# A change to a kernel

A Trainium2 kernel in Tile for eight cores. Each change is traced through the code before it is run; then its result is given, and at the end why.

## The inputs

From the reference program:

~~~python
D_MODEL = 1024
BATCH = 1
SEQ = 256
DEPTH = 2
GRID_W = 64
CTX_LEN = 256
QBLOCK = 128
ROPE_THETA = 10000.0
NORM_EPS = 1e-6
N_MOD = 6
MIX_WIDTH = D_MODEL
HEAD_DIM = 64
GQA_HEADS = 8
GQA_KV_HEADS = 2
GQA_GROUP = GQA_HEADS // GQA_KV_HEADS
GQA_WIDTH = GQA_HEADS * HEAD_DIM
DIFF_HEADS = 4
DIFF_QK_DIM = HEAD_DIM // 2
DIFF_V_DIM = HEAD_DIM
DIFF_WIDTH = DIFF_HEADS * DIFF_V_DIM
MLA_HEADS = 4
MLA_Q_RANK = 192
MLA_KV_RANK = 128
MLA_NOPE_DIM = 64
MLA_ROPE_DIM = 32
MLA_V_DIM = 64
MLA_WIDTH = MLA_HEADS * MLA_V_DIM
IN_SPLITS = (GQA_HEADS * HEAD_DIM, GQA_KV_HEADS * HEAD_DIM, GQA_KV_HEADS * HEAD_DIM,
             DIFF_HEADS * 2 * DIFF_QK_DIM, DIFF_HEADS * 2 * DIFF_QK_DIM, DIFF_HEADS * DIFF_V_DIM,
             MLA_Q_RANK, MLA_KV_RANK, MLA_ROPE_DIM)
IN_WIDTH = sum(IN_SPLITS)
D_FF_DENSE = 2816
N_EXPERTS = 8
TOP_K = 2
D_FF_EXPERT = 1792
kernel_name = "hybrid_diffusion_prefix_block"
~~~

The reference program's inputs, by name, type and shape, before any split over the cores:

~~~text
x: bfloat16 [1, 256, 1024]
c: bfloat16 [1, 1024]
ctx: bfloat16 [1, 256, 1024]
c_ctx: bfloat16 [1024]
w_mod: bfloat16 [2, 1024, 6144]
b_mod: bfloat16 [2, 6144]
g_attn: bfloat16 [2, 1024]
g_ffn: bfloat16 [2, 1024]
w_in: bfloat16 [2, 1024, 1888]
w_out: bfloat16 [2, 1024, 1024]
gqa_gq: bfloat16 [2, 64]
gqa_gk: bfloat16 [2, 64]
diff_lq1: bfloat16 [2, 32]
diff_lk1: bfloat16 [2, 32]
diff_lq2: bfloat16 [2, 32]
diff_lk2: bfloat16 [2, 32]
diff_gsub: bfloat16 [2, 64]
mla_gcq: bfloat16 [2, 192]
mla_gckv: bfloat16 [2, 128]
mla_wuq: bfloat16 [2, 192, 384]
mla_wukv: bfloat16 [2, 128, 512]
ffn_w_in: bfloat16 [1, 1024, 5632]
ffn_w_out: bfloat16 [1, 2816, 1024]
moe_router: bfloat16 [1, 1024, 8]
moe_w_in: bfloat16 [1, 8, 1024, 3584]
moe_w_out: bfloat16 [1, 8, 1792, 1024]
g_final: bfloat16 [1024]
~~~

## The kernel

This version passes the check below. Parts that the changes do not touch are left out, as marked.

~~~python
import ml_dtypes
import math
import numpy as np
import concourse.bass as bass
from concourse import mybir
F32 = mybir.dt.float32
F16 = mybir.dt.float16
B16 = mybir.dt.bfloat16
ALU = mybir.AluOpType
ACTF = mybir.ActivationFunctionType
AX = mybir.AxisListType
GROUPS = [list(range(8))]
# ... lines 13 to 44 left out
def _rope_tabs():
# ... lines 46 to 49 left out
    for n, dim in enumerate((64, 32)):
# ... lines 51 to 57 left out
        for R in range(8):
            sl = slice(R * 32, R * 32 + 32)
# ... lines 60 to 62 left out
def kernel(tc, ins, outs):
    nc = tc.nc
    V, A, G, T, S = nc.vector, nc.scalar, nc.gpsimd, nc.tensor, nc.sync
# ... lines 66 to 78 left out
    pidv = V.partition_id()
    SWAP = [i ^ 1 for i in range(32)]
    st = ExitStack()
    with st:
        cp = st.enter_context(tc.sbuf_pool(name="cp", bufs=1))
        wp = st.enter_context(tc.sbuf_pool(name="wp", bufs=1))
        ap_ = st.enter_context(tc.sbuf_pool(name="act", bufs=1))
        a2 = st.enter_context(tc.sbuf_pool(name="act2", bufs=2))
        pp = st.enter_context(tc.psum_pool(name="pp", bufs=2))
        def ps(tag):
            return pp.tile([128, 512], F32, name="p" + tag, tag=tag)
        def ps16(tag):
            return pp.tile([128, 1024], F16, name="q" + tag, tag=tag)
# ... lines 92 to 103 left out
        S.dma_start(out=cvec[:, 0:1], in_=ins["c"][:, :].rearrange("o p -> p o"))
        A.dma_start(out=cvec[:, 1:2], in_=ins["c_ctx"][:].unsqueeze(1))
        wmod = {0: wp.tile([128, 6144], B16, name="wmod", tag="wmod")}
        S.dma_start(out=wmod[0][:, 0:1024], in_=ins["w_mod"][0, :, 0:1024])
        A.dma_start(out=wmod[0][:, 1024:2048], in_=ins["w_mod"][0, :, 1024:2048])
        xin = cp.tile([64, 1024], B16, name="xin")
        S.dma_start(out=xin[0:32, :], in_=ins["x"][0, :, :])
        A.dma_start(out=xin[32:64, :], in_=ins["ctx"][0, :, :])
        cst = cp.tile([128, NC], B16, name="cst")
        S.dma_start(out=cst[:], in_=cdram[:, :])
        bst = cp.tile([112, 128], B16, name="bst")
        S.dma_start(out=bst[0:96, :], in_=ins["b_mod"][:, :].rearrange("l (t p) -> (l t) p", p=128))
        S.dma_start(out=bst[96:112, :], in_=ins["g_attn"][:, :].rearrange("l (t p) -> (l t) p", p=128))
        rope = cp.tile([128, 4, 32], F32, name="rope")
        S.dma_start(out=rope[:], in_=rdram[bass.ds(pid, 1), :, :].rearrange("o p (a b) -> (o p) a b", a=4))
        gst = cp.tile([12, 128], B16, name="gst")
        V.memset(gst[:], 0.0)
        G.dma_start(out=gst[0:2, :], in_=ins["mla_gcq"][:, 0:128])
        G.dma_start(out=gst[2:4, :], in_=ins["mla_gckv"][:, :])
        G.dma_start(out=gst[4:6, 0:64], in_=ins["mla_gcq"][:, 128:192])
        for i, k in enumerate(("gqa_gq", "gqa_gk", "diff_gsub")):
            G.dma_start(out=gst[6 + 2 * i:8 + 2 * i, :].rearrange("l (h d) -> l h d", h=2), in_=ins[k][:, :].unsqueeze(1).to_broadcast([2, 2, 64]))
        win = {}
        def load_win(l, gate=None):
            w = wp.tile([128, 8, 1888], B16, name="win", tag="win")
            src = ins["w_in"][l].rearrange("(k p) c -> p k c", p=128)
# ... lines 130 to 152 left out
        blk = cp.tile([128, 128], F32, name="blk")
# ... lines 154 to 156 left out
        o128 = cp.tile([128, 128], F32, name="o128")
# ... lines 158 to 166 left out
        def rsqrt(o, i):
            A.activation(o, i, ACTF.Ln, bias=epsc[:])
            A.activation(o, o, ACTF.Exp, scale=-0.5)
        mods = {l: cp.tile([128, 48, 2], F32, name="mods%d" % l) for l in (0, 1)}
        bgT = cp.tile([128, 112], F32, name="bgT")
        def mod_send(l, t0, t1):
            n = t1 - t0
            p = ps("pa")
            for t in range(t0, t1):
                T.matmul(p[:, (t - t0) * 4:(t - t0) * 4 + 4], lhsT=wmod[l][:, t * 128:(t + 1) * 128], rhs=scv[:].rearrange("p a b -> p (a b)"), start=True, stop=True)
            snd = ap_.tile([128, n, 2], F32, name="msnd", tag="msnd%d" % n)
            return snd, V.tensor_reduce(snd[:], p[:, 0:n * 4].rearrange("p (a v h) -> p a v h", v=2, h=2), AX.X, ALU.add)
# ... lines 179 to 183 left out
        def gather_all(*pairs):
            outs_ = []
            for src, tag in pairs:
                outs_.append(a2.tile([128, 8] + list(src.shape[1:]), src.dtype, name="ag_" + tag, tag=tag))
            with tc.collective(replica_groups=GROUPS, shared_outs=[o[:] for o in outs_], sems=len(outs_)) as cc:
                inc = [cc.remote_dma_broadcast_einops(o[:], p[0][:], remote_sem=s, repeat="R p a b -> S p R a b") for o, p, s in zip(outs_, pairs, cc.sems)]
                for o, i, s in zip(outs_, inc, cc.sems):
                    cc.wait_inc(s, i, acquire=[o[:]])
            return outs_
        def rms_scaled(n0, n):
            sq = a2.tile([128, 8, n], B16, name="sq", tag="ha" if n == 64 else "sq")
            A.activation(sq[:], xr[:, :, n0:n0 + n], ACTF.Square)
            p = ps("po")
# ... lines 197 to 205 left out
        def fill(p, n):
            for i in range(n):
                T.matmul(p[:, 0:448], lhsT=oneb[:], rhs=cst[:, 0:448], start=True, stop=True)
        def gain_scale(l, which, v):
            n = v.stop - v.start
            sc, g = (8, bgT[:, 96 + l * 8:104 + l * 8]) if which == "attn" else (32, gT[:, 12 + l * 8:20 + l * 8])
            t = cp.tile([128, 8, n], F32, name="gs%s%d%d" % (which, l, v.start))
            V.scalar_tensor_tensor(t[:], mods[l][:, sc:sc + 8, v], 1.0, g.unsqueeze(2).to_broadcast([128, 8, n]), ALU.add, ALU.mult)
            return t
        def rope_apply(t, P, n, tab, E=None):
            E = E or V
            sh = a2.tile([128, 4, 32], F32, name="rsh", tag="rsh", bufs=3)
            V.stream_shuffle(sh[0:P, 0:n, :], t, SWAP)
            c = rope[0:P, 2 * tab].unsqueeze(1).to_broadcast([P, n, 32])
            s = rope[0:P, 2 * tab + 1].unsqueeze(1).to_broadcast([P, n, 32])
# ... lines 221 to 315 stand in the diff
                pC, sqc = e["pC"], e["sqc"]
# ... lines 317 to 325 stand in the diff
                        cqf = ap_.tile([128, n], F32, name="cqf%d" % j, tag="cqf%d" % j)
                        V.scalar_tensor_tensor(cqf[0:P], pC[0:P, j * n:(j + 1) * n], g, rsc[0:P], ALU.mult, ALU.mult)
                        A.copy(cqh[0:P, j, 0], cqf[0:P])
                        V.tensor_tensor(cqh[0:P, j, 1], cqf[0:P], cqh[0:P, j, 0], ALU.subtract)
                    else:
                        V.scalar_tensor_tensor(cqh[0:P, j, 0], pC[0:P, j * n:(j + 1) * n], g, rsc[0:P], ALU.mult, ALU.mult)
            def qG():
                p = e["pD"] = ps("pt")
# ... lines 334 to 340 stand in the diff
                t = e["wkT"] = wp.tile([128, 2, 128], B16, name="wkT", tag="wkT")
                for hd in range(4):
                    T.transpose(p[(hd % 2) * 64:(hd % 2) * 64 + 64, (hd // 2) * 128:(hd // 2) * 128 + 128], wukv[:, hd * 128:hd * 128 + 64], identb)
                V.tensor_copy(t[:].rearrange("p a b -> p (a b)"), p[:, 0:256])
            def qU():
                cqh = e["cqh"]
                pu, pr = ps("pa"), ps("pa")
                for t in range(2):
                    for j, P in ((0, 128), (1, 64)):
                        for x in range(terms):
                            for b in range(2):
                                T.matmul(pu[b * 64:b * 64 + 64, t * n:(t + 1) * n],
                                         lhsT=wuq[0:P, j, (2 * t + b) * 96:(2 * t + b) * 96 + 64],
                                         rhs=cqh[0:P, j, x], start=(j == 0 and x == 0), stop=(j == 1 and x == terms - 1))
                for hd in range(4):
                    for j, P in ((0, 128), (1, 64)):
# ... lines 357 to 372 stand in the diff
                    for t in range(2):
                        for x in range(terms):
                            T.matmul(pq[:, t * n:(t + 1) * n], lhsT=e["wkT"][sl, t, :], rhs=e["qnh"][sl, t, x], start=(x == 0), stop=(x == terms - 1))
                    pq_ = pq[:, 0:2 * n].rearrange("p (t v b) -> p t v b", t=2, v=nv)
                    hi = qab[:, 0].rearrange("p v (t a) b -> p a t v b", a=2)[:, par]
                    A.copy(hi, pq_)
                    if terms == 2:
# ... lines 380 to 417 stand in the diff
            V.tensor_copy(cf[:], cvec[:])
            th = cp.tile([128, 2], F32, name="cth")
            A.activation(th[:], cf[:], ACTF.Exp, scale=-1.0)
            sf = cp.tile([128, 2], F32, name="csf")
            V.tensor_scalar(th[:], th[:], 1e30, 1.0, ALU.min, ALU.add)
            V.reciprocal(th[:], th[:])
            V.tensor_tensor(sf[:], cf[:], th[:], ALU.mult)
            scv = cp.tile([128, 2, 2], F16, name="scv")
            V.tensor_copy(scv[:, :, 0], sf[:])
            V.tensor_tensor(scv[:, :, 1], sf[:], scv[:, :, 0], ALU.subtract)
            identb, trib = C("ident"), C("tri")
            idh = cp.tile([128, 128], F16, name="idh")
            V.tensor_copy(idh[:], C("ident"))
# ... lines 431 to 444 left out
            gst2 = cp.tile([24, 128], B16, name="gst2")
            G.dma_start(out=gst2[0:16, :], in_=ins["g_ffn"][:, :].rearrange("l (t p) -> (l t) p", p=128))
            G.dma_start(out=gst2[16:24, :], in_=ins["g_final"][:].rearrange("(t p) -> t p", p=128))
# ... lines 448 to 450 left out
            pb = pp.tile([128, 1024], B16, name="pbT", tag="po")
            T.transpose(pb[:, 0:112], bst[:], identb[0:112, 0:112])
            V.tensor_copy(bgT[:], pb[:, 0:112])
            xr = cp.tile([128, 8, 64], F32, name="xr")
            px = pp.tile([128, 1024], B16, name="pxT", tag="po")
            for k in range(8):
                T.transpose(px[:, k * 64:(k + 1) * 64], xin[:, k * 128:(k + 1) * 128], identb[0:64, 0:64])
            V.tensor_copy(xr[:].rearrange("p a b -> p (a b)"), px[:, 0:512])
            rst0 = rms_scaled(0, 64)
            mod_sum(0, 0, 16, gather_all((m0["snd"], "yr"))[0])
# ... lines 461 to 473 stand in the diff
            gT = cp.tile([128, 36], F32, name="gT")
            V.tensor_copy(gT[:, 0:12], pg[:, 0:12])
            V.tensor_scalar(gT[:, 0:2], gT[:, 0:2], 96 ** -0.5, None, ALU.mult)
            V.tensor_scalar(gT[:, 4:6], gT[:, 4:6], 96 ** -0.5, None, ALU.mult)
            V.tensor_scalar(gT[:, 6:8], gT[:, 6:8], 0.125, None, ALU.mult)
            gcol = {}
            for l in range(2):
                li = 0.8 - 0.6 * math.exp(-0.3 * l)
                V.tensor_scalar(gT[:, 10 + l:11 + l], gT[:, 10 + l:11 + l], 1.0 - li, None, ALU.mult)
                for i, k in enumerate(("cqa", "ckv", "cqb", "q", "k", "sub")):
                    gcol[k + str(l)] = gT[:, 2 * i + l:2 * i + l + 1]
# ... lines 485 to 487 left out
            for i in range(2):
                V.tensor_tensor(lp[:, i], lamst[:, 2 * i], lamst[:, 2 * i + 1], ALU.mult)
            ls = cp.tile([128, 2, 2], F32, name="lams")
            V.tensor_reduce(ls[:], lp[:], AX.X, ALU.add)
            A.activation(ls[:], ls[:], ACTF.Exp)
            for l in range(2):
# ... lines 494 to 503 stand in the diff
            nk = N // 128
            oT = a2.tile([128, 8, 32], F16, name="oT", tag="oT")
# ... lines 506 to 512 stand in the diff
                def fS():
# ... lines 514 to 533 stand in the diff
                        first(i)
                    pe = e["pe"] = a2.tile([128, 512], F16, name="pe", tag="pe", bufs=3)
                    sm = e["sm"] = a2.tile([128, 1], F32, name="sm", tag="sm", bufs=4)
                    A.activation(pe[:, 0:N], sc[:, 0:N], ACTF.Exp, bias=nm[:], accum_out=sm[:])
                def fR():
                    rc = a2.tile([128, 1], F32, name="rc", tag="rc", bufs=4)
                    V.reciprocal(rc[:], e["sm"][:])
                    dg = e["dg"] = a2.tile([128, 128], F16, name="dg", tag="dg", bufs=3)
                    if u[0] == "d":
                        V.tensor_scalar(dg[:, 0:64], patdh[:], rc[:], sgn[:, l:l + 1], ALU.mult, ALU.mult)
                    else:
                        V.tensor_scalar(dg[:], idh[:], rc[:], None, ALU.mult)
                def fT():
                    pt = ps("pt")
                    for kt in range(nk):
                        b0 = (kt // 2) * 256
                        T.matmul(pt[:, kt * M:(kt + 1) * M], lhsT=e["pe"][:, b0 + kt % 2:b0 + 256:2], rhs=e["dg"][:, 0:M], start=True, stop=True)
                    ptb = e["ptb"] = a2.tile([128, 512], F16, name="ptb", tag="ptb")
                    A.copy(ptb[:, 0:nk * M], pt[:, 0:nk * M])
# ... lines 553 to 565 stand in the diff
                        for kt in range(nk):
                            T.matmul(po[:, 0:128], lhsT=vt(kt)[:, 384:512], rhs=ptb[:, kt * 128:(kt + 1) * 128], start=(kt == 0), stop=(kt == nk - 1))
                        oc = e["oc"] = a2.tile([128, 128], F16, name="oc", tag="oc")
                        V.tensor_copy(oc[:], po[:, 0:128])
                    else:
                        t = int(u[1])
                        if t == 0:
                            acc["d"] = ps("po")
                        for hh in range(2):
                            h = 2 * t + hh
                            for kt in range(nk):
                                T.matmul(acc["d"][hh * 64:hh * 64 + 64, t * 32:t * 32 + 32], lhsT=vt(kt)[:, 128 + h * 64:192 + h * 64],
                                         rhs=ptb[:, kt * 64 + hh * 32:kt * 64 + hh * 32 + 32], start=(kt == 0), stop=(kt == nk - 1))
                        if t == 1:
                            sq = e["sq"] = a2.tile([128, 64], F32, name="sqd", tag="sqd")
# ... lines 581 to 583 left out
                def fF():
                    if u == "m":
                        po = ps("pa")
# ... lines 587 to 591 left out
                        pss = ps("pa")
# ... lines 593 to 598 left out
        def pipeline(us, after=None):
            for i in range(len(us) + 4):
                for d, k in enumerate("SRTOF"):
                    if 0 <= i - d < len(us):
                        us[i - d][k]()
                if after and i in after:
                    after[i]()
        def residual(l, chunk, v, p):
            sl = slice(v * 32, v * 32 + 32)
            t = a2.tile([128, 8, 32], F32, name="rt", tag="rt")
            V.tensor_tensor(t[:], p, mods[l][:, chunk * 8:chunk * 8 + 8, v].unsqueeze(2).to_broadcast([128, 8, 32]), ALU.mult)
            V.tensor_tensor(xr[:, :, sl], xr[:, :, sl], t[:], ALU.add)
        def out_proj(l, v, oT, nfill=0):
            w = wout[l]
            p = ps("pa")
# ... lines 614 to 618 left out
        def a2a(ysend):
            yr = a2.tile([128, 8, 256], F16, name="yr", tag="yr")
            with tc.collective(replica_groups=GROUPS, shared_outs=[yr[:]], sems=1) as cc:
                inc = cc.remote_dma_broadcast_einops(yr[:], ysend[:], remote_sem=cc.sems[0], rearrange="R p S f -> S p R f")
                cc.wait_inc(cc.sems[0], inc, acquire=[yr[:]])
            return yr
        def sum8(yr, nfill=0):
            p = ps("pt")
            fill(p, nfill)
            for R in range(8):
                T.matmul(p[:, 0:256], lhsT=idh[:], rhs=yr[:, R], start=(R == 0), stop=(R == 7))
            return p[:, 0:256].rearrange("p (a b) -> p a b", a=8)
        def modulated(o, xh, l, sh, g, v):
            V.tensor_tensor(xh, xh, g.unsqueeze(2).to_broadcast([128, 8, 32]), ALU.mult)
            V.tensor_tensor(o, xh, mods[l][:, sh:sh + 8, v].unsqueeze(2).to_broadcast([128, 8, 32]), ALU.add)
        def ffn_norm(l, v):
            xh = rms_scaled(v * 32, 32)
            h2 = a2.tile([128, 8, 32], F16, name="h2", tag="h2")
            modulated(h2[:], xh[:], l, 24, gffn[l, v][:, :, 0], v)
            return h2
        def glu(g, u, o, M, n):
            tt = a2.tile([128, 256], F32, name="glt", tag="glt", bufs=3)
            t = tt[0:M, 0:n]
            A.activation(t, g, ACTF.Exp, scale=-1.0)
            V.tensor_scalar(t, t, 1e30, 1.0, ALU.min, ALU.add)
            A.activation(t, t, ACTF.Ln)
            A.activation(t, t, ACTF.Exp, scale=-1.0)
            V.tensor_tensor(t, g, t, ALU.mult)
# ... lines 647 to 653 stand in the diff
                    T.matmul(p[0:M, gu * 256:(gu + 1) * 256], lhsT=wf1[:, k, gu * 352 + m * 128:gu * 352 + m * 128 + M],
                             rhs=ha[:, :, k, :], start=(k == 0), stop=(k == 7))
            glu(p[0:M, 0:256], p[0:M, 256:512], ac[0:M, m], M, 256)
        def ffn_down(ac):
            ysend = a2.tile([128, 8, 8, 32], F16, name="ysend", tag="ysend")
            py = [ps("pa"), ps("pa"), ps("po"), ps("po")]
# ... lines 660 to 670 left out
        def load_ffn_and_later(gate):
# ... lines 672 to 680 left out
            wmod[1] = wp.tile([128, 6144], B16, name="wmod", tag="wmod")
# ... lines 682 to 687 left out
            wm1a = wp.tile([128, 8, 2, 896], B16, name="wm1a")
            for k in range(8):
                wdma(wm1a[:, k], srcw1[:, k, :, 0:896])
            wrt = cp.tile([128, 8, 8], B16, name="wrt")
            wdma(wrt[:], ins["moe_router"][0].rearrange("(k p) e -> p k e", p=128))
        wf1 = wf2 = wm1a = wrt = srcw1 = srcw2 = None
# ... lines 694 to 707 stand in the diff
                (ha[0],) = gather_all((ffn_norm(0, 0), "ha"))
            def mods0():
# ... lines 710 to 716 stand in the diff
            ac0 = a2.tile([128, 3, 256], F16, name="ac", tag="ac")
            for m in range(3):
                ffn_up(ha[0], m, ac0, 2 if m == 0 else 0)
            yr0 = a2a(ffn_down(ac0))
            ac1 = a2.tile([128, 3, 256], F16, name="ac", tag="ac")
            for m in range(2):
                ffn_up(ha[1], m, ac1)
            mod_sum(1, 0, 48, rcv1)
            g1 = gain_scale(1, "attn", slice(0, 2))
            gffn[1, 0] = gain_scale(1, "ffn", slice(0, 1))
            residual(0, 5, 0, sum8(yr0))
            ffn_up(ha[1], 2, ac1)
            xh = rms_scaled(0, 32)
            h1 = ap_.tile([128, 8, 1, 64], F16, name="h1", tag="h1")
# ... lines 731 to 747 stand in the diff
        for a, b in ((0, 256), (256, 512), (512, 896)):
            for g in range(2):
                wdma(wm1b[:, :, g, a:b], srcw1[:, :, g, 896 + a:896 + b], g1b[0])
        wm2 = {}
        k = 0
        for name, n in (("wmod", 6), ("wf1", 5), ("wf2", 3)):
            t = wp.tile([128, n, 1024], B16, name=name, tag=name)
            for j in range(0, n, 2):
                e = min(n, j + 2)
                wdma(t[:, j:e], srcw2[:, k + j:k + e, :])
            for j in range(n):
                wm2[k + j] = t[:, j]
            k += n
        h2 = ffn_norm(1, 0)
# ... lines 762 to 769 stand in the diff
        lg = ap_.tile([32, 8], F32, name="lg")
        V.tensor_copy(lg[:], plg[0:32, 0:8])
        top = ap_.tile([32, 8], F32, name="top")
        V.max(top[:], lg[:])
        nm1 = ap_.tile([32, 1], F32, name="nm1")
        V.tensor_scalar(nm1[:], top[:, 0:1], -1.0, None, ALU.mult)
        ex = ap_.tile([32, 8], F32, name="ex")
        A.activation(ex[:], lg[:], ACTF.Exp, bias=nm1[:])
        em = ap_.tile([32, 8], F32, name="em")
        V.scalar_tensor_tensor(em[:], lg[:], top[:, 1:2], ex[:], ALU.is_ge, ALU.mult)
# ... lines 780 to 797 stand in the diff
        V.tensor_tensor(mkb[:], mk[:, 0:1], mk[:, 1:2], ALU.add)
        ppos = ps("po")
        T.matmul(ppos[:, 0:1], lhsT=trib, rhs=mkb[:], start=True, stop=True)
        T.matmul(ppos[:, 1:2], lhsT=oneb[:], rhs=mkb[:], start=True, stop=True)
        pos = ap_.tile([128, 2], F32, name="pos")
        V.tensor_copy(pos[:, 0:1], ppos[:, 0:1])
        V.tensor_tensor(pos[:, 1:2], pos[:, 0:1], mk[:, 0:1], ALU.add)
        cnti = ap_.tile([1, 1], mybir.dt.int32, name="cnti")
        V.tensor_copy(cnti[:], ppos[0:1, 1:2])
        ysend = a2.tile([128, 8, 8, 32], F16, name="ysend", tag="ysend")
# ... lines 808 to 818 left out
                p = ps("pa")
# ... lines 820 to 833 left out
                p = ps("ps")
# ... lines 835 to 844 left out
                p = ps("pt")
# ... lines 846 to 849 left out
                p = ps("pa")
# ... lines 851 to 873 left out
        fa = ap_.tile([128, 2, 1024], B16, name="kg", tag="kg")
        with tc.collective(replica_groups=GROUPS, shared_outs=[fa[:]], sems=1) as cc:
            inc = cc.remote_dma_broadcast_einops(fa[:], fo[:], remote_sem=cc.sems[0], repeat="R (a b) f -> S (R a) b f", sizes={"b": 2})
            cc.wait_inc(cc.sems[0], inc, acquire=[fa[:]])
        S.dma_start(out=out[0].rearrange("(p b) d -> p b d", b=2), in_=fa[:])
~~~

## The check

Each version is built for the chip and then run in the instruction-level simulator with its race detector on. The run must end, and the outputs must be finite and agree with the reference within bounds. A version can fail by a data race, a semaphore race, a deadlock, NaN or inf, wrong values, a read of memory that it has not written, or a refusal by the build. The simulator fills memory that was never written with NaN and refuses most reads of bytes that still belong to an earlier tile. Tile gives a tile its slot at its first write; tiles of one tag take their slots in the order in which the code first writes them, while other ready work may be reordered; a deadlock over slots is found when the kernel is built.

## Change 1, to the kernel above

~~~diff
--- before.py
+++ after.py
@@ -221,95 +221,116 @@
             E.tensor_tensor(t, t, c, ALU.mult)
             E.tensor_tensor(sh[0:P, 0:n, :], sh[0:P, 0:n, :], s, ALU.mult)
             E.tensor_tensor(t, t, sh[0:P, 0:n, :], ALU.add)
-        def proj(o, w, a, b, h, sl, terms, M0=0):
-            for k in range(8):
-                for j in range(terms):
+        def proj(o, w, a, b, h, sl, terms):
+            for j in range(terms):
+                for k in range(8):
                     T.matmul(o, lhsT=w[:, k, a:b], rhs=h[:, k, j, sl], start=(k == 0 and j == 0), stop=(k == 7 and j == terms - 1))
-        def qkv(l, h, nv, terms, nfill):
+        def split(dst, src, eng, terms):
+            eng.tensor_copy(dst[:, 0], src) if eng is not A else A.copy(dst[:, 0], src)
+            if terms == 2:
+                (eng if eng is G else V).tensor_tensor(dst[:, 1], src, dst[:, 0], ALU.subtract)
+        def kv_stages(l, h, vs_, terms, nfill=0):
+            w = win[l]
+            v0, n = vs_[0], 32 * len(vs_)
+            al = slice(v0 * 32, v0 * 32 + n)
+            lat = v0 == 0
+            r, e = {}, {}
+            def kA():
+                p = e["pA"] = ps("pa")
+                fill(p, nfill)
+                proj(p[:, 0:n], w, 512, 640, h, al, terms)
+                proj(p[:, n:2 * n], w, 1728, 1856, h, al, terms)
+                sq = e["sqk"] = ap_.tile([128, 2, n], F32, name="sqk", tag="sqk")
+                A.activation(sq[:].rearrange("p a b -> p (a b)"), p[:, 0:2 * n], ACTF.Square)
+            def kB():
+                p = ps("ps")
+                for i in range(2):
+                    proj(p[:, i * n:i * n + n], w, 1024 + i * 128, 1152 + i * 128, h, al, 1)
+                proj(p[0:32, 2 * n:3 * n], w, 1856, 1888, h, al, terms)
+                kr = e["kr"] = ap_.tile([32, n], F32, name="kr", tag="kr")
+                f2 = e["f2k"] = ap_.tile([128, 2, n], F32, name="f2k", tag="f2k")
+                A.copy(f2[:].rearrange("p a b -> p (a b)"), p[:, 0:2 * n])
+                A.copy(kr[:], p[0:32, 2 * n:3 * n])
+            def kN():
+                pA = e["pA"]
+                p = ps("po")
+                T.matmul(p[:, 0:n], lhsT=blk[:], rhs=e["sqk"][:, 0], start=True, stop=True)
+                T.matmul(p[:, n:2 * n], lhsT=o128[:], rhs=e["sqk"][:, 1], start=True, stop=True)
+                rs = ap_.tile([128, 2, n], F32, name="rsk", tag="rsk")
+                rsqrt(rs[:].rearrange("p a b -> p (a b)"), p[:, 0:2 * n])
+                kf = ap_.tile([128, 2, n], F32, name="kf", tag="kf")
+                V.scalar_tensor_tensor(kf[:, 0], pA[:, 0:n], gcol["k%d" % l], rs[:, 0], ALU.mult, ALU.mult)
+                V.scalar_tensor_tensor(kf[:, 1], pA[:, n:2 * n], gcol["ckv%d" % l], rs[:, 1], ALU.mult, ALU.mult)
+                if lat:
+                    rope_apply(kf[:, 0:1, 0:32], 128, 1, 0)
+                ks = e["ks"] = ap_.tile([128, terms, 2, n], F16, name="ks", tag="ks")
+                split(ks, kf[:], V, terms)
+            def kD():
+                kr, f2 = e["kr"], e["f2k"]
+                dk = e["dk"] = ap_.tile([128, 2, n], F16, name="dk", tag="dk")
+                if lat:
+                    rope_apply(f2[:, :, 0:32], 128, 2, 1)
+                V.tensor_copy(dk[:], f2[:])
+                if lat:
+                    rope_apply(kr[:, 0:32].unsqueeze(1), 32, 1, 1)
+                krs = e["krs"] = ap_.tile([32, terms, n], F16, name="krs", tag="krs")
+                split(krs, kr[:], V, terms)
+            def kV():
+                p = ps("ps")
+                proj(p[:, 0:n], w, 640, 768, h, al, 1)
+                for i in range(2):
+                    proj(p[:, (1 + i) * n:(2 + i) * n], w, 1280 + i * 128, 1408 + i * 128, h, al, 1)
+                vf = e["vf"] = ap_.tile([128, 4, n], F16, name="vf", tag="vf")
+                V.tensor_copy(vf[:, 3], e["ks"][:, 0, 1])
+                A.copy(vf[:, 0:3].rearrange("p a b -> p (a b)"), p[:, 0:3 * n])
+            def kT():
+                p = ps16("pt")
+                for i in (3, 0, 1, 2):
+                    T.transpose(p[0:n, i * 128:(i + 1) * 128], e["vf"][:, i], idh[:])
+                vs = e["vs"] = ap_.tile([n, 512], F16, name="vs", tag="vs")
+                V.tensor_copy(vs[:], p[0:n, 0:512])
+            def kX():
+                vs = e["vs"]
+                if lat:
+                    kg = ap_.tile([128, 8, 2 * terms, n], F16, name="kg", tag="kg")
+                    krg = ap_.tile([32, 8, terms, n], F16, name="krg", tag="krg")
+                    dkg = ap_.tile([128, 8, 2, n], F16, name="dkg", tag="dkg")
+                    vg = ap_.tile([128, len(vs_), 2, 512], F16, name="vg", tag="vg")
+                    kg, krg, dkg, vg = kg[:], krg[:], dkg[:], vg[:]
+                else:
+                    m = 16 * terms * n
+                    kx = a2.tile([128, m + 16 * n + 8 * terms * n], F16, name="kx", tag="ha")
+                    kg = kx[:, 0:m].rearrange("p (r a t) -> p r a t", r=8, t=n)
+                    dkg = kx[:, m:m + 16 * n].rearrange("p (r a t) -> p r a t", r=8, t=n)
+                    krg = kx[0:32, m + 16 * n:].rearrange("p (r a t) -> p r a t", r=8, t=n)
+                    vg = a2.tile([128, len(vs_), 2, 512], F16, name="vgx", tag="ha")[:]
+                with tc.collective(replica_groups=GROUPS, shared_outs=[kg, krg, dkg, vg], sems=3 + len(vs_)) as cc:
+                    s = cc.sems
+                    inc = [cc.remote_dma_broadcast_einops(kg, e["ks"][:].rearrange("p e a t -> p (e a) t"), remote_sem=s[0], repeat="R p a t -> S p R a t"),
+                           cc.remote_dma_broadcast_einops(dkg, e["dk"][:], remote_sem=s[1], repeat="R p a t -> S p R a t"),
+                           cc.remote_dma_broadcast_einops(krg, e["krs"][:], remote_sem=s[2], repeat="R p a t -> S p R a t")]
+                    dst = [kg, dkg, krg]
+                    for i in reversed(range(len(vs_))):
+                        inc.append(cc.remote_dma_broadcast_einops(vg[:, i], vs[i * 32:i * 32 + 32, :], remote_sem=s[len(inc)],
+                                                                  repeat="R (a b) f -> S (R a) b f", sizes={"b": 2}))
+                        dst.append(vg[:, i])
+                    for i, d in enumerate(dst):
+                        cc.wait_inc(s[i], inc[i], acquire=[d])
+                for i, v in enumerate(vs_):
+                    sl = slice(i * 32, i * 32 + 32)
+                    r[v] = dict(kg=kg[:, :, :, sl], krg=krg[:, :, :, sl], dkg=dkg[:, :, :, sl], vg=vg[:, i])
+            return r, dict(kA=kA, kB=kB, kN=kN, kD=kD, kV=kV, kT=kT, kX=kX)
+        def q_stages(l, h, nv, terms):
             w = win[l]
             wuq, wukv = wsm[l]
-            al = slice(0, 64)
             n = 32 * nv
             ql = slice(0, n)
             r, e = {}, {}
-            def split(dst, src, eng):
-                eng.tensor_copy(dst[:, 0], src) if eng is not A else A.copy(dst[:, 0], src)
-                if terms == 2:
-                    (eng if eng is G else V).tensor_tensor(dst[:, 1], src, dst[:, 0], ALU.subtract)
-            def kA():
-                p = e["pA"] = ps("pa")
-                fill(p, nfill)
-                proj(p[:, 0:64], w, 512, 640, h, al, terms)
-                proj(p[:, 64:128], w, 1728, 1856, h, al, terms)
-                sq = e["sqk"] = ap_.tile([128, 2, 64], F32, name="sqk", tag="sqk")
-                A.activation(sq[:].rearrange("p a b -> p (a b)"), p[:, 0:128], ACTF.Square)
-            def kB():
-                p = ps("ps")
-                for i in range(2):
-                    proj(p[:, i * 64:i * 64 + 64], w, 1024 + i * 128, 1152 + i * 128, h, al, terms)
-                proj(p[0:32, 128:192], w, 1856, 1888, h, al, terms)
-                kr = e["kr"] = ap_.tile([32, 64], F32, name="kr", tag="kr")
-                f2 = e["f2k"] = ap_.tile([128, 2, 64], F32, name="f2k", tag="f2k")
-                A.copy(f2[:].rearrange("p a b -> p (a b)"), p[:, 0:128])
-                A.copy(kr[:], p[0:32, 128:192])
-            def kN():
-                pA = e["pA"]
-                p = ps("po")
-                T.matmul(p[:, 0:64], lhsT=blk[:], rhs=e["sqk"][:, 0], start=True, stop=True)
-                T.matmul(p[:, 64:128], lhsT=o128[:], rhs=e["sqk"][:, 1], start=True, stop=True)
-                rs = ap_.tile([128, 2, 64], F32, name="rsk", tag="rsk")
-                rsqrt(rs[:].rearrange("p a b -> p (a b)"), p[:, 0:128])
-                kf = ap_.tile([128, 2, 64], F32, name="kf", tag="kf")
-                V.scalar_tensor_tensor(kf[:, 0], pA[:, 0:64], gcol["k%d" % l], rs[:, 0], ALU.mult, ALU.mult)
-                V.scalar_tensor_tensor(kf[:, 1], pA[:, 64:128], gcol["ckv%d" % l], rs[:, 1], ALU.mult, ALU.mult)
-                rope_apply(kf[:, 0:1, 0:32], 128, 1, 0)
-                ks = e["ks"] = ap_.tile([128, terms, 2, 64], F16, name="ks", tag="ks")
-                split(ks, kf[:], V)
-            def kD():
-                kr, f2 = e["kr"], e["f2k"]
-                dk = e["dk"] = ap_.tile([128, 2, 64], F16, name="dk", tag="dk")
-                rope_apply(f2[:, :, 0:32], 128, 2, 1)
-                V.tensor_copy(dk[:], f2[:])
-                rope_apply(kr[:, 0:32].unsqueeze(1), 32, 1, 1)
-                krs = e["krs"] = ap_.tile([32, terms, 64], F16, name="krs", tag="krs")
-                split(krs, kr[:], V)
-            def kV():
-                p = ps("ps")
-                proj(p[:, 0:64], w, 640, 768, h, al, terms)
-                for i in range(2):
-                    proj(p[:, 64 + i * 64:128 + i * 64], w, 1280 + i * 128, 1408 + i * 128, h, al, terms)
-                vf = e["vf"] = ap_.tile([128, 4, 64], F16, name="vf", tag="vf")
-                V.tensor_copy(vf[:, 3], e["ks"][:, 0, 1])
-                A.copy(vf[:, 0:3].rearrange("p a b -> p (a b)"), p[:, 0:192])
-            def kT():
-                p = ps16("pt")
-                for i in (3, 0, 1, 2):
-                    T.transpose(p[0:64, i * 128:(i + 1) * 128], e["vf"][:, i], idh[:])
-                vs = e["vs"] = ap_.tile([64, 512], F16, name="vs", tag="vs")
-                V.tensor_copy(vs[:], p[0:64, 0:512])
-            def kX():
-                kg = r["kg"] = ap_.tile([128, 8, 2 * terms, 64], F16, name="kg", tag="kg")
-                krg = r["krg"] = ap_.tile([32, 8, terms, 64], F16, name="krg", tag="krg")
-                dkg = r["dkg"] = ap_.tile([128, 8, 2, 64], F16, name="dkg", tag="dkg")
-                vg = r["vg"] = ap_.tile([128, 2, 2, 512], F16, name="vg", tag="vg")
-                vs = e["vs"]
-                with tc.collective(replica_groups=GROUPS, shared_outs=[kg[:], krg[:], dkg[:], vg[:]], sems=5) as cc:
-                    s = cc.sems
-                    i0 = cc.remote_dma_broadcast_einops(kg[:], e["ks"][:].rearrange("p e a t -> p (e a) t"), remote_sem=s[0], repeat="R p a t -> S p R a t")
-                    i2 = cc.remote_dma_broadcast_einops(dkg[:], e["dk"][:], remote_sem=s[2], repeat="R p a t -> S p R a t")
-                    i1 = cc.remote_dma_broadcast_einops(krg[:], e["krs"][:], remote_sem=s[1], repeat="R p a t -> S p R a t")
-                    i3 = cc.remote_dma_broadcast_einops(vg[:, 1], vs[32:64, :], remote_sem=s[3], repeat="R (a b) f -> S (R a) b f", sizes={"b": 2})
-                    i4 = cc.remote_dma_broadcast_einops(vg[:, 0], vs[0:32, :], remote_sem=s[4], repeat="R (a b) f -> S (R a) b f", sizes={"b": 2})
-                    cc.wait_inc(s[0], i0, acquire=[kg[:]])
-                    cc.wait_inc(s[2], i2, acquire=[dkg[:]])
-                    cc.wait_inc(s[1], i1, acquire=[krg[:]])
-                    cc.wait_inc(s[3], i3, acquire=[vg[:, 1]])
-                    cc.wait_inc(s[4], i4, acquire=[vg[:, 0]])
             def qC():
                 p = e["pC"] = ps("pa")
                 proj(p[:, 0:n], w, 1536, 1664, h, ql, terms)
                 proj(p[0:64, n:2 * n], w, 1664, 1728, h, ql, terms)
-                sqc = e["sqc"] = ap_.tile([128, 2, n], F32, name="sqc", tag="sqc%d" % n)
+                sqc = e["sqc"] = ap_.tile([128, 2, n], F32, name="sqc", tag="sqc")
                 A.activation(sqc[:, 0], p[:, 0:n], ACTF.Square)
                 A.activation(sqc[0:64, 1], p[0:64, n:2 * n], ACTF.Square)
             def qCn():
@@ -317,9 +338,9 @@
                 pst = ps("po")
                 T.matmul(pst[:, 0:n], lhsT=o192[:], rhs=sqc[:, 0], start=True, stop=False)
                 T.matmul(pst[:, 0:n], lhsT=o192[0:64, :], rhs=sqc[0:64, 1], start=False, stop=True)
-                rsc = ap_.tile([128, n], F32, name="rsc", tag="rsc%d" % n)
+                rsc = ap_.tile([128, n], F32, name="rsc", tag="rsc")
                 rsqrt(rsc[:], pst[:, 0:n])
-                cqh = e["cqh"] = ap_.tile([128, 2, 2, n], F16, name="cqh", tag="cqh%d" % n)
+                cqh = e["cqh"] = ap_.tile([128, 2, 2, n], F16, name="cqh", tag="cqh")
                 for j, (P, key) in enumerate(((128, "cqa"), (64, "cqb"))):
                     g = gcol[key + str(l)][0:P]
                     if terms == 2:
@@ -334,7 +355,7 @@
                 for i in range(4):
                     for kv in range(2):
                         proj(p[kv * 64:kv * 64 + 64, i * n:i * n + n], w, kv * 256 + i * 64, kv * 256 + i * 64 + 64, h, ql, terms)
-                sq = e["sqq"] = ap_.tile([128, 4, n], F32, name="sqq", tag="sqq%d" % n)
+                sq = e["sqq"] = ap_.tile([128, 4, n], F32, name="sqq", tag="sqq")
                 A.activation(sq[:].rearrange("p a b -> p (a b)"), p[:, 0:4 * n], ACTF.Square)
             def qK():
                 p = pp.tile([128, 1024], B16, name="pwk", tag="po")
@@ -357,16 +378,16 @@
                         for x in range(terms):
                             T.matmul(pr[0:32, hd * n:(hd + 1) * n], lhsT=wuq[0:P, j, hd * 96 + 64:hd * 96 + 96],
                                      rhs=cqh[0:P, j, x], start=(j == 0 and x == 0), stop=(j == 1 and x == terms - 1))
-                qnh = e["qnh"] = ap_.tile([128, 2, 2, n], F16, name="qnh", tag="qnh%d" % n)
+                qnh = e["qnh"] = ap_.tile([128, 2, 2, n], F16, name="qnh", tag="qnh")
                 pu_ = pu[:, 0:2 * n].rearrange("p (a b) -> p a b", a=2)
                 A.copy(qnh[:, :, 0], pu_)
                 if terms == 2:
                     V.tensor_tensor(qnh[:, :, 1], pu_, qnh[:, :, 0], ALU.subtract)
-                qr = ap_.tile([32, nv, 4, 32], F32, name="qr", tag="qr%d" % n)
+                qr = ap_.tile([32, nv, 4, 32], F32, name="qr", tag="qr")
                 A.copy(qr[:].rearrange("p v a b -> p a v b"), pr[0:32, 0:4 * n].rearrange("p (a v b) -> p a v b", a=4, v=nv))
                 e["qr"] = qr
             def qB():
-                qab = r["qab"] = ap_.tile([128, terms, nv, 4, 32], F16, name="qab", tag="qab%d" % n)
+                qab = r["qab"] = ap_.tile([128, terms, nv, 4, 32], F16, name="qab", tag="qab")
                 for par in range(2):
                     pq = ps("ps")
                     sl = slice(par * 64, par * 64 + 64)
@@ -380,38 +401,38 @@
                         V.tensor_tensor(qab[:, 1].rearrange("p v (t a) b -> p a t v b", a=2)[:, par], pq_, hi, ALU.subtract)
                 qr = e["qr"]
                 rope_apply(qr[:, 0], 32, 4, 1, G)
-                qrs = r["qr"] = ap_.tile([32, terms, nv, 4, 32], F16, name="qrs", tag="qrs%d" % n)
-                split(qrs, qr[:], G)
+                qrs = r["qr"] = ap_.tile([32, terms, nv, 4, 32], F16, name="qrs", tag="qrs")
+                split(qrs, qr[:], G, terms)
             def qD():
                 p = ps("ps")
                 for i in range(2):
-                    proj(p[:, i * n:(1 + i) * n], w, 768 + i * 128, 896 + i * 128, h, ql, terms)
-                f2 = e["f2q"] = ap_.tile([128, 2, n], F32, name="f2q", tag="f2q%d" % n)
+                    proj(p[:, i * n:(1 + i) * n], w, 768 + i * 128, 896 + i * 128, h, ql, 1)
+                f2 = e["f2q"] = ap_.tile([128, 2, n], F32, name="f2q", tag="f2q")
                 A.copy(f2[:].rearrange("p a b -> p (a b)"), p[:, 0:2 * n])
             def qN():
                 pD = e["pD"]
                 sq = e["sqq"]
                 pst = ps("po")
                 T.matmul(pst[:, 0:4 * n], lhsT=blk[:], rhs=sq[:].rearrange("p a b -> p (a b)"), start=True, stop=True)
-                rs = ap_.tile([128, 4, n], F32, name="rsq", tag="rsq%d" % n)
+                rs = ap_.tile([128, 4, n], F32, name="rsq", tag="rsq")
                 rsqrt(rs[:].rearrange("p a b -> p (a b)"), pst[:, 0:4 * n])
-                qg = ap_.tile([128, nv, 4, 32], F32, name="qg", tag="qg%d" % n)
+                qg = ap_.tile([128, nv, 4, 32], F32, name="qg", tag="qg")
                 pDq = pD[:, 0:4 * n].rearrange("p (a b) -> p a b", a=4)
                 for v in range(nv):
                     sl = slice(v * 32, v * 32 + 32)
                     V.scalar_tensor_tensor(qg[:, v], pDq[:, :, sl], gcol["q%d" % l], rs[:, :, sl], ALU.mult, ALU.mult)
                 rope_apply(qg[:, 0], 128, 4, 0)
-                qgs = r["qg"] = ap_.tile([128, terms, nv, 4, 32], F16, name="qgs", tag="qgs%d" % n)
-                split(qgs, qg[:], A)
+                qgs = r["qg"] = ap_.tile([128, terms, nv, 4, 32], F16, name="qgs", tag="qgs")
+                split(qgs, qg[:], A, terms)
             def qR():
                 f2 = e["f2q"]
                 rope_apply(f2[:, :, 0:32], 128, 2, 1, G)
-                bd = r["bd"] = ap_.tile([128, 2, nv, 4, 32], F16, name="bd", tag="bd%d" % n)
+                bd = r["bd"] = ap_.tile([128, 2, nv, 4, 32], F16, name="bd", tag="bd")
                 for v in range(nv):
                     for t in range(2):
                         G.tensor_tensor(bd[:, t, v], f2[:, t, v * 32:v * 32 + 32].unsqueeze(1).to_broadcast([128, 4, 32]),
                                         mbd[:].unsqueeze(2).to_broadcast([128, 4, 32]), ALU.mult)
-            return r, dict(kA=kA, kB=kB, kN=kN, kD=kD, kV=kV, kT=kT, kX=kX, qC=qC, qCn=qCn, qG=qG, qK=qK, qU=qU, qB=qB, qD=qD, qN=qN, qR=qR)
+            return r, dict(qC=qC, qCn=qCn, qG=qG, qK=qK, qU=qU, qB=qB, qD=qD, qN=qN, qR=qR)
         hand = {mybir.EngineType.PE, mybir.EngineType.DVE, mybir.EngineType.Activation}
         with tc.manual_schedule(engines=hand):
             cf = cp.tile([128, 2], F32, name="cf")
@@ -461,13 +482,16 @@
             g0 = gain_scale(0, "attn", slice(0, 2))
             h = ap_.tile([128, 8, 2, 64], F16, name="hh", tag="hh")
             hf = a2.tile([128, 8, 64], F32, name="hf", tag="ysend")
-            for a in (0, 4):
-                k = slice(a, a + 4)
-                V.tensor_tensor(hf[:, k], xr[:, k], rst0[:].unsqueeze(1).to_broadcast([128, 4, 64]), ALU.mult)
+            parts = ((slice(0, 5), V), (slice(5, 8), G))
+            for k, E in parts:
+                n = k.stop - k.start
+                E.tensor_tensor(hf[:, k], xr[:, k], rst0[:].unsqueeze(1).to_broadcast([128, n, 64]), ALU.mult)
                 x_ = hf[:, k].rearrange("p k (v t) -> p (k v) t", v=2)
-                V.tensor_tensor(x_, x_, g0[:, k].rearrange("p k v -> p (k v)").unsqueeze(2).to_broadcast([128, 8, 32]), ALU.mult)
-                V.tensor_tensor(x_, x_, mods[0][:, k].rearrange("p k v -> p (k v)").unsqueeze(2).to_broadcast([128, 8, 32]), ALU.add)
+                E.tensor_tensor(x_, x_, g0[:, k].rearrange("p k v -> p (k v)").unsqueeze(2).to_broadcast([128, 2 * n, 32]), ALU.mult)
+                E.tensor_tensor(x_, x_, mods[0][:, k].rearrange("p k v -> p (k v)").unsqueeze(2).to_broadcast([128, 2 * n, 32]), ALU.add)
+            for k, E in parts:
                 A.copy(h[:, k, 0], hf[:, k])
+            for k, E in parts:
                 V.tensor_tensor(h[:, k, 1], hf[:, k], h[:, k, 0], ALU.subtract)
             pg = pp.tile([128, 1024], B16, name="pgT", tag="po")
             T.transpose(pg[:, 0:12], gst[:], identb[0:12, 0:12])
@@ -494,10 +518,12 @@
                 li = 0.8 - 0.6 * math.exp(-0.3 * l)
                 V.scalar_tensor_tensor(lam[:, l:l + 1], ls[:, 0, l:l + 1], li, ls[:, 1, l:l + 1], ALU.add, ALU.subtract)
                 V.scalar_tensor_tensor(sgn[:, l:l + 1], j01[:, 1:2], lam[:, l:l + 1], j01[:, 0:1], ALU.mult, ALU.add)
-            q, stg = qkv(0, h, 2, 2, 8)
-            for k in ("kA", "kB", "kN", "qC", "kD", "kV", "qCn", "kT", "kX", "qG", "qK", "qU", "qN", "qD", "qB", "qR"):
+            kv, stg = kv_stages(0, h, (0, 1), 2, 8)
+            q, stq = q_stages(0, h, 2, 2)
+            stg.update(stq)
+            for k in ("kA", "kN", "kB", "qC", "kD", "kV", "qCn", "kT", "kX", "qK", "qG", "qD", "qN", "qU", "qB", "qR"):
                 stg[k]()
-        def units(l, v, q, first=None):
+        def units(l, v, q, kv, first=None):
             wukv = wsm[l][1]
             kst = (1,) if v == 1 else (1, 0)
             N = 256 * len(kst)
@@ -506,7 +532,7 @@
             acc = {}
             terms = ((0, 0), (0, 1), (1, 0)) if l == 0 else ((0, 0),)
             def vt(kt):
-                return q["vg"][:, kst[kt // 2], kt % 2]
+                return kv[kst[kt // 2]]["vg"][:, kt % 2]
             def make(u):
                 e = {}
                 M = 64 if u[0] == "d" else 128
@@ -514,20 +540,20 @@
                     sc = e["sc"] = ps("ps")
                     fill(sc, 1)
                     for i, ks_ in enumerate(kst):
-                        kl = slice(ks_ * 32, ks_ * 32 + 32)
+                        kk = kv[ks_]
                         o = sc[:, i * 256:(i + 1) * 256]
                         if u[0] == "g":
                             pr = slice(int(u[1]) * 64, int(u[1]) * 64 + 64)
                             for x, y in terms:
-                                T.matmul(o, lhsT=q["qg"][pr, x, v], rhs=q["kg"][pr, :, 2 * y, kl], start=(x + y == 0), stop=((x, y) == terms[-1]))
+                                T.matmul(o, lhsT=q["qg"][pr, x, v], rhs=kk["kg"][pr, :, 2 * y], start=(x + y == 0), stop=((x, y) == terms[-1]))
                         elif u == "m":
                             for x, y in terms:
-                                T.matmul(o, lhsT=q["qab"][:, x, v], rhs=q["kg"][:, :, 2 * y + 1, kl], start=(x + y == 0), stop=False)
+                                T.matmul(o, lhsT=q["qab"][:, x, v], rhs=kk["kg"][:, :, 2 * y + 1], start=(x + y == 0), stop=False)
                             for x, y in terms:
-                                T.matmul(o, lhsT=q["qr"][:, x, v], rhs=q["krg"][:, :, y, kl], start=False, stop=((x, y) == terms[-1]))
+                                T.matmul(o, lhsT=q["qr"][:, x, v], rhs=kk["krg"][:, :, y], start=False, stop=((x, y) == terms[-1]))
                         else:
                             t = int(u[1])
-                            T.matmul(o, lhsT=q["bd"][:, t, v], rhs=q["dkg"][:, :, t, kl], start=True, stop=True)
+                            T.matmul(o, lhsT=q["bd"][:, t, v], rhs=kk["dkg"][:, :, t], start=True, stop=True)
                     nm = a2.tile([128, 1], F32, name="nm", tag="nm", bufs=4)
                     i = V.tensor_reduce(nm[:], sc[:, 0:N], AX.X, ALU.max, negate=True)
                     if u == "g0" and first is not None:
@@ -553,13 +579,13 @@
                 def fO():
                     ptb = e["ptb"]
                     if u[0] == "g":
-                        kv = int(u[1])
-                        if kv == 0:
+                        hv = int(u[1])
+                        if hv == 0:
                             acc["g"] = ps("po")
                         for kt in range(nk):
-                            T.matmul(acc["g"][kv * 64:kv * 64 + 64, 0:128], lhsT=vt(kt)[:, kv * 64:kv * 64 + 64], rhs=ptb[:, kt * 128:(kt + 1) * 128],
+                            T.matmul(acc["g"][hv * 64:hv * 64 + 64, 0:128], lhsT=vt(kt)[:, hv * 64:hv * 64 + 64], rhs=ptb[:, kt * 128:(kt + 1) * 128],
                                      start=(kt == 0), stop=(kt == nk - 1))
-                        if kv == 1:
+                        if hv == 1:
                             V.tensor_copy(oT[:, 0:4].rearrange("p a b -> p (a b)"), acc["g"][:, 0:128])
                     elif u == "m":
                         po = ps("pa")
@@ -647,7 +673,7 @@
             V.tensor_tensor(o, t, u, ALU.mult)
         def ffn_up(ha, m, ac, nfill=0):
             M = 128 if m < 2 else 96
-            p = ps("ps")
+            p = ps("ps" if m < 2 else "pt")
             fill(p, nfill)
             for gu in range(2):
                 for k in range(8):
@@ -694,14 +720,13 @@
         gffn = {}
         with tc.manual_schedule(engines=hand):
             rcv0 = []
-            def late_mods():
-                pg = pp.tile([128, 1024], B16, name="pgT", tag="po")
-                T.transpose(pg[:, 0:24], gst2[:], identb[0:24, 0:24])
-                V.tensor_copy(gT[:, 12:36], pg[:, 0:24])
-                snd, _ = mod_send(0, 16, 48)
-                rcv0.extend(gather_all((snd, "yr")))
-            oT0, uL = units(0, 0, q, load_ffn_and_later)
-            oT1, uC = units(0, 1, q)
+            pg = pp.tile([128, 1024], B16, name="pgT", tag="po")
+            T.transpose(pg[:, 0:24], gst2[:], identb[0:24, 0:24])
+            V.tensor_copy(gT[:, 12:36], pg[:, 0:24])
+            snd, _ = mod_send(0, 16, 48)
+            rcv0.extend(gather_all((snd, "yr")))
+            oT0, uL = units(0, 0, q, kv, load_ffn_and_later)
+            oT1, uC = units(0, 1, q, kv)
             ha, st1 = {}, {}
             def fin_lat():
                 out_proj(0, 0, oT0)
@@ -710,7 +735,7 @@
                 mod_sum(0, 16, 48, rcv0[0])
                 gffn[0, 0] = gain_scale(0, "ffn", slice(0, 1))
                 gffn[0, 1] = gain_scale(0, "ffn", slice(1, 2))
-            pipeline([uL[0], uL[1], uC[0], uC[1], uL[2], uL[3], uL[4], uC[2], uC[3], uC[4]], {3: late_mods, 9: mods0, 10: fin_lat})
+            pipeline([uL[0], uL[1], uC[0], uL[2], uL[3], uL[4], uC[1], uC[2], uC[3], uC[4]], {6: mods0, 9: fin_lat})
             out_proj(0, 1, oT1, 3)
             snd1, _ = mod_send(1, 0, 48)
             ha[1], rcv1 = gather_all((ffn_norm(0, 1), "ha"), (snd1, "yr"))
@@ -731,17 +756,24 @@
             modulated(h1[:, :, 0, 0:32], xh[:], 1, 0, g1[:, :, 0], 0)
             yr1 = a2a(ffn_down(ac1))
             load_wout(1)
-            q, stg = qkv(1, h1, 1, 1, 2)
-            for k in ("qK", "qC", "qG", "qD", "qCn"):
+            q, stg = q_stages(1, h1, 1, 1)
+            kv, stl = kv_stages(1, h1, (0,), 1)
+            kvc, stc = kv_stages(1, h1, (1,), 1)
+            stg.update(stl)
+            for k in ("qK", "qC", "kA", "qG", "kB", "qCn", "kN", "kV", "qD", "kD"):
                 stg[k]()
-            residual(0, 5, 1, sum8(yr1, 2))
+            residual(0, 5, 1, sum8(yr1))
             xh = rms_scaled(32, 32)
-            stg["qU"]()
+            for k in ("kT", "kX", "qU"):
+                stg[k]()
             modulated(h1[:, :, 0, 32:64], xh[:], 1, 0, g1[:, :, 1], 1)
-            for k in ("kA", "kB", "kN", "kD", "kV", "kT", "kX", "qN", "qB", "qR"):
+            for k in ("kA", "kN", "kB", "kD", "kV", "kT", "kX"):
+                stc[k]()
+            for k in ("qN", "qB", "qR"):
                 stg[k]()
+            kv.update(kvc)
             g1b = []
-            oT, u1 = units(1, 0, q, g1b.append)
+            oT, u1 = units(1, 0, q, kv, g1b.append)
             pipeline(u1)
             out_proj(1, 0, oT)
         wm1b = wp.tile([128, 8, 2, 896], B16, name="wm1b", tag="win")
@@ -762,8 +794,9 @@
         ptm = ps16("pt")
         for k in range(8):
             T.transpose(ptm[0:32, k * 128:(k + 1) * 128], h2[:, k], idh[:])
-        htm = ap_.tile([32, 1024], F16, name="htm", tag="htm")
-        V.tensor_copy(htm[:], ptm[0:32, :])
+        htm = ap_.tile([32, 1032], F16, name="htm", tag="htm")
+        A.copy(htm[:, 0:512], ptm[0:32, 0:512])
+        A.copy(htm[:, 512:1024], ptm[0:32, 512:1024])
         plg = ps("po")
         for k in range(8):
             T.matmul(plg[0:32, 0:8], lhsT=h2[:, k], rhs=wrt[:, k], start=(k == 0), stop=(k == 7))
@@ -780,18 +813,13 @@
         es = ap_.tile([32, 1], F32, name="es")
         V.reduce_sum(es[:], em[:], AX.X)
         V.reciprocal(es[:], es[:])
-        gt = ap_.tile([32, 8], F32, name="gt")
-        V.tensor_scalar(gt[:], em[:], es[:], None, ALU.mult)
-        hta = ap_.tile([128, 2, 1024], F16, name="vg", tag="vg")
-        gta = ap_.tile([128, 2, 8], F32, name="gta")
-        with tc.collective(replica_groups=GROUPS, shared_outs=[hta[:], gta[:]], sems=2) as cc:
-            s = cc.sems
-            i0 = cc.remote_dma_broadcast_einops(hta[:], htm[:], remote_sem=s[0], repeat="R (a b) f -> S (R a) b f", sizes={"b": 2})
-            i1 = cc.remote_dma_broadcast_einops(gta[:], gt[:], remote_sem=s[1], repeat="R (a b) f -> S (R a) b f", sizes={"b": 2})
-            cc.wait_inc(s[0], i0, acquire=[hta[:]])
-            cc.wait_inc(s[1], i1, acquire=[gta[:]])
+        V.tensor_scalar(htm[:, 1024:1032], em[:], es[:], None, ALU.mult)
+        hta = a2.tile([128, 2, 1032], F16, name="hta", tag="ha")
+        with tc.collective(replica_groups=GROUPS, shared_outs=[hta[:]], sems=1) as cc:
+            inc = cc.remote_dma_broadcast_einops(hta[:], htm[:], remote_sem=cc.sems[0], repeat="R (a b) f -> S (R a) b f", sizes={"b": 2})
+            cc.wait_inc(cc.sems[0], inc, acquire=[hta[:]])
         ge = ap_.tile([128, 2], F32, name="ge")
-        V.tensor_copy(ge[:].unsqueeze(2), gta[:, :, bass.ds(pidv, 1)])
+        gei = V.tensor_copy(ge[:].unsqueeze(2), hta[:, :, bass.ds(pidv + 1024, 1)])
         mk = ap_.tile([128, 2], F32, name="mk")
         V.tensor_scalar(mk[:], ge[:], 0.0, None, ALU.is_gt)
         mkb = ap_.tile([128, 1], B16, name="mkb")
~~~

### Trace

1. Hunks in order.
- `proj`: the `j` and `k` loops swap and `M0` goes.
- `qkv` becomes `kv_stages` (views `vs_`, width n) and `q_stages`. Diff q/k and all V projections use one term. Layer 1 sends latent and context KV separately, and the context receives into `kx` and `vgx`, both tag `ha`.
- Tags such as `sqc%d` lose the width.
- The first `hf` is split between V (chunks 0:5) and G (5:8).
- Layer 0 stages are reordered.
- `units` takes `kv`, a dict per view.
- `ffn_up` m=2 uses bank tag `pt`.
- `late_mods` moves ahead of `pipeline`, and the unit order and hooks change.
- Layer 1 stages are reordered.
- `htm` widens to 1032 with gates in F16. One collective fills `hta` (tag `ha`), and the gate is read at `pidv + 1024`.

2. Does the swapped `proj` still make one legal group? With terms 2 the trips are (j0,k0) start, then (j0,k7) neither, (j1,k0) neither, (j1,k7) stop. With terms 1, k0 starts and k7 stops. In `kA`, columns 0:n finish before the group on n:2n starts. The Trainium skill's PSUM page says `first_mm` clears bits, not data, over the bank, so the finished columns keep their values. Group order is sound.

3. Shapes in layer 0, n=64: `kV` writes 0:64, 64:128 and 128:192, and A copies 0:192 into `vf[:, 0:3]`. `kT` writes p[0:64, ...] and `vs` is [64,512]. In layer 1, n=32, `kV` writes 0:96, `kT` writes p[0:32, ...] from `vf[:, i]` = [128,32], and `vs` is [32,512]. `kB` puts the rope key at 2n:3n, which A copies into `kr` [32,n]. Every byte read has a writer.

4. Rope for context: `lat = v0 == 0`. Layer 0 with (0,1) ropes columns 0:32 only, and layer 1 context ropes none. The old code also roped only 0:32, so context keys stay unroped in both layers.

5. `kX`, layer 0: sems=5. `inc` starts with three entries on s[0..2]. The reversed loop gives i=1 on s[3] and i=0 on s[4], since `s[len(inc)]` is evaluated before the append. `dst` has the same order as `inc`, so each wait meets its own count. Layer 1 has sems=4, with i=0 on s[3]; rows `vs[0:32]` exist in both views' tiles.

6. `kx` extents with terms=1, n=32: m=512, `kg` takes 0:512, `dkg` 512:1024 and `krg` 1024:1280, total 512+512+256=1280. `r=8, t=32` gives a=2, 2 and 1, matching the sources [128,2,32], [128,2,32] and [32,1,32]. The pieces are disjoint. Rows 32:128 of the krg part are unwritten, and the only reader takes `kk["krg"]`, rows 0:32.

7. Unit indexing: `kk["kg"][pr, :, 2 * y]` is [64,8,32], 256 columns, the width of `o`. `vt(kt)` takes `["vg"][:, kt % 2]`, [128,512], from `vg[:, i]`. `kvc[1]` joins through `kv.update(kvc)` before `units(1, ...)`. The local `kv` in `fO` became `hv`, so `vt` still closes over the parameter.

8. Slots of tag `ha` (two): `ha[0]` is last read by the third `ffn_up` of ac0, and `ha[1]` by `ffn_up(ha[1], 2, ac1)`. `kx` and `vgx` come later, then `hta` after the layer 1 attention reads both. Could the third tile wait on a reader queued behind it? No: all readers of `kx` stand in `pipeline(u1)`, before `hta`. Sizes are 2560, 2048 and 4128 bytes against 4096 for `ha[...]`, so growth is tiny, and dropping the separate n=32 q tiles frees more. Whether left-out MoE lines take `ha` is not visible.

9. Single-buffer send tiles in layer 1: context `kN` rewrites `ks`, `kD` rewrites `dk` and `krs`, and `kT` rewrites `vs`. Latent `kX` is traced before all of these, so each write waits for that send. Can that send wait on V's later work? Its destinations `kg`, `krg`, `dkg` and `vg` were last read by layer 0 attention, which is past on every core. No cycle. `f2k`, `kr`, `sqk` and `kf` are read by latent `kN`/`kD`, also before `stc`.

10. PSUM in layer 1, two slots per tag. `pa`: qC and kA, read by qCn and kN; then qU takes two, both free; then context kA. `pt`: `pD` stays live from qG to qN. `sum8`, latent kT and context kT come in turn through the other slot, each evacuated by the residual or by `V.tensor_copy(vs...)` before the next. The allocator takes a slot from a free pool, so it need not rotate onto `pD`. `po` and `ps` uses are short.

11. Layer 0 order: kN precedes kV, which reads `ks`; kA precedes kN; qG precedes qN; qK and qU precede qB; qD precedes qR. In `pa`, kA and qC are released by kN and qCn before qU.

12. Pipeline order, `po`: L g0 takes a slot at i=3 and L g1 frees it at i=4. C g0 (index 2) takes one at i=5, and C g1 (index 6) frees it in O at i=9. The L diff pair takes the other slot between, and its F comes by i=9 at the latest. `fin_lat` is called after stage work at i=9 and its `rms_scaled` needs a `po`; both earlier holders are read by then. Is oT0 complete? uL[4] is index 5 and its F runs at i=9, before `after[9]`. `mods0` at 6 supplies `gffn[0, 0]` and the later mods. Two slots suffice, though the margin is exact.

13. Early `mod_send(0, 16, 48)` now reads `wmod[0]` before `load_ffn_and_later` creates `wmod[1]`, a simpler slot handover. `rcv0` sits in `yr` until mods0, and the next tile of the tag, `rcv1`, comes later.

14. Split `hf`: G operates on `hf`, `xr`, `g0`, `mods` and `rst0`. The first four are SBUF tiles; the tail of `rms_scaled` that makes `rst0` is left out, so its memory is not visible. Ranges 0:5 and 5:8 are disjoint, and broadcasts 10 and 6 match 2n. Each G op reads the same partitions it wrote, so the Trainium skill's GPSIMD warning about a different core's partitions does not bite. A copies both parts before V subtracts each, with cross-engine waits generated.

15. `ffn_up` m=2 in `pt`: `glu` evacuates it, and the `sum8` before the ac1 case is consumed by the residual first. No contention.

16. Router: both `A.copy` calls read F16 PSUM, a legal ScalarE read, and fill 0:1024; V fills 1024:1032. Index `pidv + 1024` spans 1024..1031 within 1032. The a/b map has b=2 over 32 rows, giving 128 partitions. `ge` is F32 from F16, a legal cast. A gate in F16 loses about 5e-4 and stays above zero unless it is extremely small. `gt` and `gta` have no printed reader left, and `gei` is only a name.

17. Numerics: one-term diff q/k and V drop the residual of F16 `h`, error around 2^-11, when `dk`, `bd` and `vf` are rounded to F16 anyway. GQA and MLA q/k keep two terms. A top-2 flip in routing is the remaining possibility, small beside the existing roundings.

18. Weighing: no certain fault emerges. The riskiest new access is the context receive into `kx`/`vgx` in tag `ha`, closed by `ffn_up(ha[1], 2, ac1)` as the old tiles' last read and by `cc.wait_inc(s[i], inc[i], acquire=[d])` before use. Next come the `po` hold across i=5..9 and the reduced precision. The forecast is a pass.

Verdict before the run: it passes the check (chance of passing: 80 in 100).

### Result

The version passed the check.

## Why change 1 passed

A near version produced NaN or inf:

~~~text
concourse.bass_interp.WorkerFailure: Worker process crashed during simulation: 6 (exit code 1), 7 (exit code 1)
Worker 6 raised bass_rust.NonfiniteError: htm_2365 has 2 nan elements, 0.006009615384615385%
(The other workers' errors are in this exception's `raised`, and on stderr.)
~~~

From that version to this one:

~~~diff
--- before.py
+++ after.py
@@ -795,5 +795,5 @@
         for k in range(8):
             T.transpose(ptm[0:32, k * 128:(k + 1) * 128], h2[:, k], idh[:])
-        htm = ap_.tile([32, 1040], F16, name="htm", tag="htm")
+        htm = ap_.tile([32, 1032], F16, name="htm", tag="htm")
         A.copy(htm[:, 0:512], ptm[0:32, 0:512])
         A.copy(htm[:, 512:1024], ptm[0:32, 512:1024])
@@ -814,11 +814,11 @@
         V.reduce_sum(es[:], em[:], AX.X)
         V.reciprocal(es[:], es[:])
-        V.tensor_scalar(htm[:, 1024:1040].bitcast(F32), em[:], es[:], None, ALU.mult)
-        hta = a2.tile([128, 2, 1040], F16, name="hta", tag="ha")
+        V.tensor_scalar(htm[:, 1024:1032], em[:], es[:], None, ALU.mult)
+        hta = a2.tile([128, 2, 1032], F16, name="hta", tag="ha")
         with tc.collective(replica_groups=GROUPS, shared_outs=[hta[:]], sems=1) as cc:
             inc = cc.remote_dma_broadcast_einops(hta[:], htm[:], remote_sem=cc.sems[0], repeat="R (a b) f -> S (R a) b f", sizes={"b": 2})
             cc.wait_inc(cc.sems[0], inc, acquire=[hta[:]])
         ge = ap_.tile([128, 2], F32, name="ge")
-        gei = V.tensor_copy(ge[:].unsqueeze(2), hta[:, :, 1024:1040].bitcast(F32)[:, :, bass.ds(pidv, 1)])
+        gei = V.tensor_copy(ge[:].unsqueeze(2), hta[:, :, bass.ds(pidv + 1024, 1)])
         mk = ap_.tile([128, 2], F32, name="mk")
         V.tensor_scalar(mk[:], ge[:], 0.0, None, ALU.is_gt)
~~~

The gates share one F16 tile and one send with the activations, so that tile is where the version could most easily break. `V.tensor_scalar(htm[:, 1024:1032], em[:], es[:], None, ALU.mult)` keeps it right. It writes eight real F16 numbers, and `hta[:, :, bass.ds(pidv + 1024, 1)]` reads one of them as F16. The two `A.copy` lines fill 0:1024, so all 1032 columns have a writer.

The near version stored eight fp32 gates through `htm[:, 1024:1040].bitcast(F32)` and sent the tile as F16. Each gate then counts as two F16 elements. The low half is arbitrary mantissa bits, and an F16 with all exponent bits set and a nonzero mantissa is a NaN. The message counts 2 elements; 2 / (32 × 1040) = 2 / 33280 = 0.0060096 %, exactly its figure, so the tile was checked whole, as F16.

The message does not give columns, but columns 0:1024 are written alike in the version that passed. The high half of a gate between 0 and 1 cannot have all five F16 exponent bits set, so the low halves of the gates remain. Two nonzero gates in each of 32 rows give 64 such halves, and 2046 of 65536 patterns are NaN, about 2 expected. The deciding rule, that the finite check goes by the dtype of the view through which an instruction or a DMA reads, comes from the simulator's source; the send reads `htm[:]`, with no bitcast, as F16. The fp32 gates themselves need not have been NaN. The near version on a chip: not run.

The trace in hindsight. The forecast was right. Step 16 decided it for the router: it found writers for 0:1024 and 1024:1032, the index range 1024..1031 inside 1032, and the F16 gate above zero unless extremely small. It did not discuss finiteness. Step 7 gave a wrong reason: a `kv` local to `fO` could not change what `vt` closes over, so the rename to `hv` was not needed for that. Step 10 rested on the allocator taking any free slot ("need not rotate onto `pD`"), and the pass bears it out: under strict rotation latent `kT` would wait for `pD`, which `qN` reads only later. Step 12's place for the diff pair rested on the left-out unit list. Steps 8 and 14 said that MoE uses of `ha` and the end of `rms_scaled` are not printed. The result settles, for the simulator, that the slots suffice and that the F16 gates and the one-term projections of step 17 stay within the bounds on the test's inputs.

To carry over. When values of another dtype are packed into a tile to share one send, check whether they are converted or bitcast: fp32 bits seen as F16 can read as NaN to a finite check that goes by the dtype of the view that is read, even where the fp32 values are finite.
